# A change to a kernel

A Trainium2 kernel in raw Bass. Each change is traced through the code before it is run; then its result is given, and at the end why.

## The inputs

From the reference program:

~~~python
D_MODEL = 1024
BATCH = 1
SEQ = 256
DEPTH = 2
D_MIX = D_MODEL
GLA_HEADS = 4
GLA_DK = 64
GLA_DV = 128
GLA_QK = GLA_HEADS * GLA_DK
GLA_WIDTH = GLA_HEADS * GLA_DV
GLA_LOWRANK = 16
GLA_TAU = 16.0
GLA_CHUNK = 64
SSD_HEADS = 8
SSD_HEADDIM = 64
SSD_WIDTH = SSD_HEADS * SSD_HEADDIM
SSD_GROUPS = 2
SSD_STATE = 64
SSD_BC = SSD_GROUPS * SSD_STATE
SSD_CONV = 4
SSD_CONV_DIM = SSD_WIDTH + 2 * SSD_BC
SSD_CHUNK = 128
D_FF = 3584
N_EXPERTS = 8
TOP_K = 2
EPS = 1e-6
IN_SIZES = (GLA_QK, GLA_QK, GLA_WIDTH, GLA_WIDTH, GLA_LOWRANK,
            SSD_WIDTH, SSD_WIDTH, SSD_BC, SSD_BC, SSD_HEADS)
IN_SPLITS = [int(s) for s in np.cumsum(IN_SIZES)[:-1]]
D_IN_PROJ = int(sum(IN_SIZES))
DEPTH_2 = 1
GRID_W = 64
CTX_LEN = 256
N_MOD = 6
D_HY = 512
HY_ORDER = 2
HY_BANDS = 16
HY_EMB = 1 + 2 * HY_BANDS
HY_FFN = 64
HY_DECAY_TARGET = 1e-2
HY_FAST_PCT = 0.3
HY_SLOW_PCT = 1.5
NA_HEADS = 8
HEAD_DIM = 64
D_NA = NA_HEADS * HEAD_DIM
WIN_ROWS = 8
WIN_COLS = 16
ROPE_THETA = 10000.0
def setup_inputs(seed=0):
    out = dict(first_inputs(seed))
    for name, value in second_inputs(seed + 1).items():
        if name != "x":
            out[name + "_2"] = value
    return out
def setup_inputs(seed=0):
    import zlib
    import numpy as np
    out = dict(_drawn_inputs(seed))
    spreads = {}
    factors = {'gla_norm_w': 3.875,
     'conv_b': 3.036,
     'ssd_norm_w': 3.441,
     'norm1_g_2': 3.35,
     'b_in_2': 2.815,
     'hy_conv_b_2': 3.485,
     'hy_f1_b_2': 4.127,
     'hy_f2_b_2': 3.364,
     'hy_f3_b_2': 3.024,
     'hy_sin_freq_2': 6.095,
     'q_norm_g_2': 8.0,
     'k_norm_g_2': 22.097,
     'na_rpb_2': 64.0,
     'norm2_g_2': 8.0,
     'peer_u_2': 2.783}
    for name, (base, spread) in spreads.items():
        noise = np.random.default_rng([zlib.crc32(name.encode()), seed]).standard_normal(out[name].shape)
        drawn = base * np.exp(spread * noise) if base else spread * noise
        out[name] = jnp.asarray(drawn.astype(out[name].dtype))
    for name, factor in factors.items():
        out[name] = (out[name] * factor).astype(out[name].dtype)
    return out
~~~

## The kernel

This version passes the check below. Parts that the changes do not touch are left out, as marked.

~~~python
import math
from collections import deque
from contextlib import ExitStack
from itertools import chain
import numpy as np
import concourse.bass as bass
from concourse import mybir
ALU = mybir.AluOpType
ACT = mybir.ActivationFunctionType
AX = mybir.AxisListType
F32 = mybir.dt.float32
U32 = mybir.dt.uint32
BF16 = mybir.dt.bfloat16
I32 = mybir.dt.int32
F32R = mybir.dt.float32r
D = 1024
# ... lines 17 to 20 left out
ARENA = 22848
# ... lines 22 to 62 left out
    def mark(self, inst, name=None):
        inst.then_inc(self.sem, 1)
        self.n[self.name] += 1
        if name is not None:
            self.at[name] = self.now
        return inst
# ... lines 69 to 75 left out
        self.banks, self.emptied = banks, {}
        self.restart()
    def restart(self):
        self.n, self.held, self.bank, self.before = {}, {}, {}, {}
# ... lines 80 to 82 left out
        self.before[name], self.held[i], self.bank[name] = self.held.get(i), name, self.banks[i]
# ... lines 84 to 89 left out
        self.emptied, self.loaded, self.buf, self.slot, self.half = {}, {}, {}, {}, {}
        self.restart()
    def restart(self):
        self.n, self.order, self.held, self.before = 0, list(range(len(self.bufs))), {}, {}
# ... lines 94 to 96 left out
        self.before[name] = list(dict.fromkeys(self.held[h] for h in halves if h in self.held))
# ... lines 98 to 120 left out
    turn, had, out = deque(range(NOWN + 4)), {}, []
# ... lines 122 to 132 left out
def program(nc, T):
    with ExitStack() as ctx:
# ... lines 135 to 138 left out
        P = Count({s: sem(f"pe_{s}") for s in STAGES})
        V = Count({s: sem(f"dve_{s}") for s in STAGES})
        A = Count({s: sem(f"act_{s}") for s in STAGES})
# ... lines 142 to 145 left out
        xT = sb("xT", 2048).rearrange("p (k t) -> p k t", k=8)
# ... lines 147 to 149 left out
        selb = sb("sel", 1024)
        with ExitStack() as stage:
            hflat = stage.enter_context(nc.sbuf_tensor("h", [128, 2048], F32))[:, :]
            slots = [stage.enter_context(nc.sbuf_tensor(f"ring{i}", [128, SLOT], F32))[:, :] for i in range(NSLOT)]
            arena = stage.enter_context(nc.sbuf_tensor("arena", [128, ARENA], F32))[:, :]
# ... lines 155 to 157 left out
        hT = hflat.rearrange("p (k t) -> p k t", k=8)
# ... lines 159 to 162 left out
        psum = ctx.enter_context(nc.psum_tensor("ps", [128, 4096], F32))[:, :]
        ps = Psum([psum[:, 512 * i:512 * i + 512] for i in range(8)])
# ... lines 165 to 170 left out
        def pvc(name, i=0, n=1, rows=128):
            o = PV[name][0] + i
            return pv[0:rows, o:o + n]
# ... lines 174 to 181 left out
        def v4(x, k):
            return x.rearrange("p (k t) -> p k t", k=k)
# ... lines 184 to 190 left out
        ident, ones, bones = cst("ident"), cst("ones"), cst("bones")
        m2 = mods[:, 96:192].rearrange("p (c m) -> p c m", c=2)
        mod = [mods[:, 0:48], mods[:, 48:96], m2[:, 0, :], m2[:, 1, :]]
        scr_end = arena[:, ARENA - 3336:ARENA - 1024]
        eps, spare = small[:, 26:27], small[:, 27:28]
# ... lines 196 to 286 left out
        def second_memory():
# ... lines 288 to 303 left out
            m.scr = arena[:, buf.at - 2312:buf.at]
# ... lines 305 to 316 left out
            m.r16 = {x: hct[:, 272 + 16 * i:288 + 16 * i] for i, x in enumerate(("q", "k", "kc"))}
# ... lines 318 to 322 left out
        def peer_memory():
# ... lines 324 to 334 left out
            m.index = [buf(128).bitcast(I32) for t in range(2)]
            m.dots, m.coef = buf(256), buf(256)
            m.diag = [v4(selb[:, 512 * i:512 * i + 512], 4) for i in range(2)]
            m.waste = accb
# ... lines 339 to 344 stand in the diff
            b, had = ROWS[i]
            if b < NOWN:
                return pr.own[b], P["rows", had] if had is not None else P["tokens", 0, 1]
# ... lines 348 to 351 left out
        mx, fm, mo, se2, pr = mixer_memory(), ffn_memory(), moe_memory(), second_memory(), peer_memory()
# ... lines 353 to 372 left out
        dense_at = {u: n for n, u in enumerate(dense)}
        unit_at = {u: n for n, u in enumerate(units)}
        def cols_of(name, n=512):
            return v4(ring.buf[name][:, 0:8 * n], 8)
        def rows_of(name, n=4, cols=D):
            return v4(ring.buf[name][:, 0:n * cols], n)
        def acc(m):
            return ps.banks[m // 2][:, 256 * (m % 2):256 * (m % 2) + 256]
        def half(b, j):
            return b[:, 256 * j:256 * j + 256]
        def sp(e):
# ... lines 384 to 397 left out
            for n in range(4):
                if n == 1:
                    e.dma_start(xT, T["xT"].rearrange("p (k t) -> p k t", k=8)).then_inc(in_x[0], 16)
                for h, name in enumerate(ada0[n].names):
                    load_half(name, ada0[n].w[:, 2048 * h:2048 * h + 2048])
            for l in range(2):
# ... lines 404 to 407 left out
                for n in ("xs", "qk", "v", "z"):
                    load(("w_in", l, n), T[f"w_{n}{l}"])
                    if l == 0 and n == "xs":
                        e.dma_start(ms, T["ms"]).then_inc(in_ms[0], 16)
                        e.dma_start(selb[0:8, :], T["sel"]).then_inc(in_sel[0], 16)
# ... lines 413 to 437 left out
            e.wait_ge(*P["moe done"])
            e.wait_ge(*V["moe done"])
            e.wait_ge(*A["moe done"])
# ... lines 441 to 448 left out
            e.wait_ge(*P["norm done"])
            e.wait_ge(*V["first done"])
            e.wait_ge(*A["norm done"])
            e.dma_start(hc, T["hc"]).then_inc(in_hc[0], 16)
            e.dma_start(se2.ctxT, T["ctxT"].rearrange("(k p) t -> p k t", p=128)).then_inc(in_ctx[0], 16)
# ... lines 454 to 479 left out
            for t, k in ((0, 0), (0, 4), (1, 0), (1, 4)):
                e.wait_ge(*V["out", t, k])
                e.dma_start(T["out"][t].rearrange("p (k j) -> p k j", k=8)[:, k:k + 4, :],
                            xT[:, k:k + 4, 128 * t:128 * t + 128]).then_inc(out_stored[0], 16)
            e.wait_ge(*out_stored)
        def pe(e):
            def bank(name, among=range(8)):
                b = ps.place(name, among)
                if ps.free(name):
                    e.wait_ge(*ps.free(name))
                return b
            def summed(out, pairs):
                for i, (a, b) in enumerate(pairs):
                    last = e.matmul(out, a, b, start=(i == 0), stop=(i == len(pairs) - 1))
                return last
            def turned(b, ins):
                at = 0
                for x in ins:
                    k, m = x.shape
                    last = e.transpose(b[0:m, at:at + k], x, ident[0:k, 0:k])
                    at += k
                return last
            def three(out, xs, ws, start, stop):
                e.matmul(out, xs[0], ws[0], start=start, stop=False, skip_group_check=True)
                e.matmul(out, xs[0], ws[1], start=False, stop=False, skip_group_check=True)
                return e.matmul(out, xs[1], ws[0], start=False, stop=stop, skip_group_check=True)
# ... lines 506 to 519 left out
                    P.mark(last, (*name, m0 // 2))
            def norm_sum(name, p, among=HALF):
                if p == 0:
# ... lines 523 to 532 stand in the diff
            def summed_as(out, pairs, name):
                for i, (a, b) in enumerate(pairs):
# ... lines 535 to 546 stand in the diff
                P.stage(f"mix{l}")
                arrived(("w_in", l, "rest"))
                tile = cols_of(("w_in", l, "rest"), 280)
                b = bank(("alr", l))
                P.mark(summed_as(b[0:16, 0:256], [(tile[:, k, 264:280], hT[:, k, :]) for k in range(8)],
                                 ("hT", "norm1", l)), ("alr", l))
                b = bank(("dt", l))
                P.mark(summed(b[0:8, 0:256], [(tile[:, k, 256:264], hT[:, k, :]) for k in range(8)]), ("dt", l))
                proj(tile, 0, 2, hT, ("bc", l))
# ... lines 556 to 559 left out
                for c in range(2):
                    last = e.matmul(half(b, c), pvc(f"gla_a_w{l}", 128 * c, 128, rows=16), m.alr[0:16, :],
# ... lines 562 to 564 left out
                proj(cols_of(("w_in", l, "xs")), 0, 4, hT, ("xs", l))
                done(("w_in", l, "xs"))
                arrived(("w_in", l, "qk"))
                proj(cols_of(("w_in", l, "qk")), 0, 4, hT, ("qk", l))
# ... lines 569 to 574 left out
                for p in range(4):
                    b = bank(("cb", l, p))
                    for j in range(2):
                        h = 2 * p + j
                        last = e.matmul(half(b, j), selb[0:8, 128 * h:128 * h + 128], m.cum[0:8, :],
# ... lines 580 to 660 left out
                e.wait_ge(*V["rstd", ("osum", l)])
                for q in range(2):
                    b = bank(("onorm", l, q))
                    for j in range(2):
                        for t in range(2):
                            at = 4 * t + 2 * q + j
                            last = e.matmul(b[:, 256 * j + 128 * t:256 * j + 128 * t + 128],
                                            m.orr[:, at:at + 1].to_broadcast([128, 128]), ident, start=True, stop=True)
# ... lines 669 to 683 left out
                for n in range(2):
                    arrived(("w_out", l, n))
                    tile = cols_of(("w_out", l, n))
                    for mm in range(4 * n, 4 * n + 4):
                        c = 128 * (mm - 4 * n)
                        for k in range(4):
                            e.matmul(acc(mm), tile[:, k, c:c + 128], m.merged[:, k, :],
                                     start=(k == 0 and mm % 2 == 0), stop=False, skip_group_check=True)
                    if n == 0:
                        b = bank(("ynorm", l), HALF)
                        e.wait_ge(*A["ysq", l])
                        P.mark(summed(b[:, 0:256], [(ones, m.ysq[:, k, :]) for k in range(4)]), ("ynorm", l))
                e.wait_ge(*V["merged", l])
                for n in range(2):
                    tile = cols_of(("w_out", l, n))
                    for mm in range(4 * n, 4 * n + 4):
                        c = 128 * (mm - 4 * n)
                        for k in range(4, 8):
                            last = e.matmul(acc(mm), tile[:, k, c:c + 128], m.merged[:, k, :], start=False,
                                            stop=(k == 7), skip_group_check=True)
                        P.mark(last, ("mix", l, mm))
                        if mm % 2 and mm > 1:
# ... lines 706 to 711 stand in the diff
                    bank(("ff", i), (i,))
                def split(*unit):
                    e.wait_ge(*V["low", unit])
# ... lines 715 to 748 left out
                for m in range(8):
# ... lines 750 to 753 left out
                    P.mark(last, ("ff", m))
                    if m % 2 and m > 1:
                        norm_sum(("norm1", 1), m // 2 - 1)
# ... lines 757 to 762 stand in the diff
                b = bank("router")
                for t in range(2):
                    last = summed_as(b[:, 8 * t:8 * t + 8],
                                     [(hT[:, k, 128 * t:128 * t + 128], m.rw[:, k, :]) for k in range(8)],
                                     ("hT", "norm2", 1))
                P.mark(last, "router")
                for t in range(2):
                    for q in range(2):
                        b = bank(("htm", t, q))
                        P.mark(turned(b, [hT[:, 4 * q + k, 128 * t:128 * t + 128] for k in range(4)]),
# ... lines 773 to 776 left out
                summed(b[:, 8:16], [(ones, m.ch[:, 0:8]), (cst("tri"), m.ch[:, 8:16])])
                P.mark(summed(b[:, 16:24], [(ones, m.ch[:, 0:8]), (ones, m.ch[:, 8:16])]), "places")
            def experts(turn):
                m = mo
# ... lines 781 to 806 left out
                def down(i):
# ... lines 808 to 812 left out
                    for h in range(2):
                        high, low = (v4(p, 2) for p in split(("md", turn, i, h)))
                        for j in range(2):
                            acts = m.ath[:, 2 * h + j, :], m.atl[:, 2 * h + j, :]
                            for n in range(2):
                                c = slice(512 * n, 512 * n + 512)
                                last = three(ps.banks[3 + n], acts, (high[:, j, c], low[:, j, c]),
# ... lines 820 to 851 left out
            for l in range(2):
                P.stage(f"norm{l}")
                mixer(l)
                if l == 0:
                    dense_ffn()
# ... lines 857 to 874 stand in the diff
                        pass
            def piece(c0, i, n, rhs, ready):
                if i == 0:
# ... lines 878 to 888 left out
            def piece_tm(i, rhs, ready):
# ... lines 890 to 895 left out
                P.mark(summed(b, [(rhs[:, k, 128 * t:128 * t + 128], tile[:, k, :]) for k in range(8)]
                              + [(ones[0:1, :], pvc("bv", 0, 512, rows=1))]), ("p2", 2560, i))
# ... lines 898 to 913 left out
            pieces = [piece(c0, i, 2, hT, "hT x") for c0 in (0, 512, 1024, 1536) for i in range(2)]
            pieces += [piece(2048, i, 4, hT if i < 2 else m.ctxT, "hT x" if i < 2 else "hT ctx") for i in range(4)]
            pieces += [piece_tm(i, hT if i < 2 else m.ctxT, "hT x" if i < 2 else "hT ctx") for i in range(4)]
            fill(1)
            norm("norm_ctx")
            e.wait_ge(*in_hc)
            for i, (wname, rows) in enumerate((("f1w", 33), ("f2w", 64), ("f3w", 64))):
                b = bank(("sin", i))
                if i:
# ... lines 923 to 928 stand in the diff
            for o in range(2):
                for dr in range(2):
                    for t in range(2):
# ... lines 932 to 940 left out
                for i in range(4):
                    e.wait_ge(*A["abs", o, i])
                    last = e.matmul(b, ones, (m.tmp, m.rn)[i % 2], start=(i == 0), stop=(i == 3))
# ... lines 944 to 982 left out
            for x in ("q", "k", "kc"):
# ... lines 984 to 992 left out
                e.wait_ge(*V["rstd", ("qksum", x)])
# ... lines 994 to 1022 left out
            for i, (h, t) in enumerate(its):
                b = bank(("turn", i))
                e.wait_ge(*V["scaled", i])
# ... lines 1026 to 1044 left out
                arrived(("w_out2", n))
                proj(cols_of(("w_out2", n)), 0, 4, m.gate, ("mix2", n), pairs=None if n else "merged2")
                done(("w_out2", n))
# ... lines 1048 to 1053 stand in the diff
                    if i == 0:
                        arrived(("w_pq", h // 2))
                        bank(("pq", h), ASIDE)
                    c, out = 256 * (h % 2) + 128 * (i // 2), half(ps.bank["pq", h], i // 2)
                    for k in range(4 * (i % 2), 4 * (i % 2) + 4):
                        if h == 0:
                            e.wait_ge(*A["hT peer", k])
                        last = e.matmul(out, tile[:, k, c:c + 128], hT[:, k, :], start=(k == 0), stop=(k == 7))
# ... lines 1062 to 1075 left out
            def tokens(t):
                for q in range(2):
                    b = bank(("tokens", t, q), (4 + 2 * t + q,))
                    P.mark(turned(b, [hT[:, 4 * q + k, 128 * t:128 * t + 128] for k in range(4)]), ("tokens", t, q))
# ... lines 1080 to 1088 left out
            for g, (first, n) in enumerate(GROUPS):
# ... lines 1090 to 1099 left out
                for j in range(n):
                    i = first + j
                    rows = row_buffer(i)[0]
                    for c in range(8):
                        last = e.matmul(ps.banks[2 * t + c // 4][:, 128 * (c % 4):128 * (c % 4) + 128],
                                        rows[:, 1024 + 128 * c:1152 + 128 * c], m.diag[g % 2][:, j, :],
                                        start=(i % 128 == 0 and c % 4 == 0), stop=(i % 128 == 127),
                                        skip_group_check=True)
# ... lines 1108 to 1112 left out
        def dve(e):
            def v(inst, name=None):
                V.mark(inst, name)
                e.wait_ge(*V.now)
            def emptied(name):
                ps.emptied[name] = V.now
            def taken(name):
                e.wait_ge(*P[name])
                return ps.bank[name]
            def rstd(name, out):
# ... lines 1123 to 1140 stand in the diff
                e.wait_ge(*A["h high", k])
                v(e.scalar_tensor_tensor(fm.hl[:, k, :], fm.h[:, k, :], mod[0][:, 24 + k:25 + k],
                                         fm.hh[:, k, :].bitcast(F32), ALU.add, ALU.subtract), ("h low", k))
# ... lines 1144 to 1147 left out
            def residual(src, gate, m, name=None):
                v(e.scalar_tensor_tensor(xT[:, m, :], src, gate[:, m:m + 1], xT[:, m, :], ALU.mult, ALU.add), name)
            def ada(t):
                n = 4 // len(t.names)
                for h, name in enumerate(t.names):
# ... lines 1153 to 1155 left out
                    for m in range(n):
                        o = 4 * t.n + n * h + m
                        for s, out in zip(t.s, t.outs):
                            v(e.tensor_tensor_reduce(t.waste, tile[:, m, :], s, 1.0, pvc(t.bias, o), ALU.mult,
                                                     ALU.add, out[:, o:o + 1]))
# ... lines 1161 to 1164 left out
                    next(pieces, None)
            V.stage("ada")
            v(e.memset(eps, EPS), "eps")
# ... lines 1168 to 1174 stand in the diff
                V.stage(f"mix{l}")
                hidden = chain.from_iterable(ada(t) for t in behind[f"mix{l}"])
                b = taken(("alr", l))
                v(e.tensor_copy(m.alr[0:16, :], b[0:16, 0:256]), ("alr", l))
                emptied(("alr", l))
                v(e.tensor_scalar(m.dts[0:8, :], taken(("dt", l))[0:8, 0:256], pvc(f"dt_bias{l}", rows=8), None,
                                  ALU.add), ("dt", l))
# ... lines 1182 to 1184 left out
                for c in range(2):
                    v(e.tensor_scalar(m.la[:, c, :], half(b, c), pvc(f"gla_a_b{l}", c), None, ALU.add), ("la", l))
                emptied(("la", l))
                e.wait_ge(*A["exp abs dt", l])
                v(e.tensor_scalar(m.sp[0:8, :], m.sp[0:8, :], 1.0, None, ALU.add), ("1 + exp dt", l))
                e.wait_ge(*A["exp abs la", l])
                v(e.tensor_scalar(m.lt, m.lt, 1.0, None, ALU.add), ("1 + exp la", l))
                some(hidden, 1)
                e.wait_ge(*A["ln dt", l])
                v(e.scalar_tensor_tensor(m.dts[0:8, :], m.dts[0:8, :], 0.0, m.sp[0:8, :], ALU.max, ALU.add))
# ... lines 1195 to 1197 left out
                v(e.tensor_tensor_scan(m.cum[0:8, :], cst("scan128", rows=8), m.sp[0:8, :], 0.0, ALU.mult, ALU.add),
# ... lines 1199 to 1201 left out
                for c in range(2):
                    v(e.tensor_tensor_scan(m.la[:, c, :], cst("scan64"), m.lt[:, c, :], 0.0, ALU.mult, ALU.add),
# ... lines 1204 to 1206 left out
                def conv(k):
                    v(e.tensor_scalar(m.xc[:, k, :], m.xbc[:, k, 0:256], pvc(f"conv_w{l}", k), pvc(f"conv_b{l}", k),
                                      ALU.mult, ALU.add))
                    for j in range(1, 4):
                        v(e.scalar_tensor_tensor(m.xc[:, k, :], m.xbc[:, k, j:j + 256], pvc(f"conv_w{l}", 6 * j + k),
                                                 m.xc[:, k, :], ALU.mult, ALU.add), ("conv", l, k))
# ... lines 1213 to 1344 left out
            def dense_ffn():
                V.stage("ffn0")
                hidden = chain.from_iterable(ada(t) for t in behind["ffn0"])
                for f in range(7):
# ... lines 1349 to 1353 left out
                    for j in range(4):
                        e.wait_ge(*A["sil", f, j])
                        v(e.tensor_tensor(fm.sil[:, j, :], fm.sil[:, j, :], ps.bank["gu", f, j][:, 256:512],
# ... lines 1357 to 1368 left out
                for m in range(8):
                    e.wait_ge(*P["ff", m | 1])
                    residual(acc(m), mod[0][:, 40:48], m, ("x", "ffn", m // 2))
                    emptied(("ff", m // 2))
            def route():
                m = mo
                V.stage("moe")
# ... lines 1376 to 1388 left out
                v(e.tensor_tensor(m.ch, m.m8, m.oh, ALU.add), "chosen")
                e.wait_ge(*A["margin"])
                v(e.tensor_scalar(m.sm[:, 4:6], m.sm[:, 2:4], 1.0, None, ALU.add))
                v(e.reciprocal(m.sm[:, 4:6], m.sm[:, 4:6]))
                v(e.tensor_tensor(m.sm[:, 6:8], m.sm[:, 2:4], m.sm[:, 4:6], ALU.mult))
                for t in range(2):
                    v(e.tensor_scalar(tile(m.g8, t), tile(m.m8, t), m.sm[:, 4 + t:5 + t], None, ALU.mult))
                    v(e.scalar_tensor_tensor(tile(m.g8, t), tile(m.oh, t), m.sm[:, 6 + t:7 + t], tile(m.g8, t), ALU.mult,
                                             ALU.add))
                b = taken("places")
                v(e.scalar_tensor_tensor(m.pos, b[:, 0:16], 1.0, m.ch, ALU.add, ALU.mult))
                v(e.tensor_scalar(m.pos, m.pos, -1.0, None, ALU.add))
            def overflow():
# ... lines 1402 to 1408 stand in the diff
                v(e.tensor_tensor(ring_low[ring.half[unit]], ring.buf[unit],
                                  mo.high[unit_at[unit] % NHIGH].bitcast(F32), ALU.subtract), ("low", unit))
            def experts(turn):
                m = mo
                if turn:
                    v(e.tensor_scalar(m.pos, m.pos, -128.0, None, ALU.add))
# ... lines 1415 to 1425 left out
                def gathered(x):
                    for q in range(2):
                        c = slice(4 * q, 4 * q + 4)
                        e.wait_ge(*A["xg", turn, x, q])
                        v(e.tensor_tensor(m.xgl[x % 2][:, c, :], v4(ps.bank["xg", turn, x, q], 4),
# ... lines 1431 to 1436 left out
                def act_low(i):
                    e.wait_ge(*A["act high", turn, i])
                    v(e.tensor_tensor(m.atl, v4(ps.bank["mt", turn, i], 4), m.ath.bitcast(F32), ALU.subtract),
                      ("act low", turn, i))
                    emptied(("mt", turn, i))
                def combined(x):
                    for p in range(4):
                        b = taken(("mout", turn, x, p))
                        for j in range(2):
                            residual(half(b, j), mod[1][:, 40:48], 2 * p + j)
# ... lines 1447 to 1455 left out
                for i in range(56):
# ... lines 1457 to 1474 left out
                    v(e.tensor_tensor(m.acts[i % 2], m.acts[i % 2], ps.bank["mu", turn, i], ALU.mult), ("mact", turn, i))
                    emptied(("mu", turn, i))
                    if i < 55:
                        low("mg", i + 1, 0)
                        low("mg", i + 1, 1)
# ... lines 1480 to 1485 stand in the diff
                norm(("norm1", l), xT, pvc(f"norm1_w{l}", 0, 8), mod[l][:, 8:16], hT, scr_end, l == 0)
                mixer(l)
# ... lines 1488 to 1509 stand in the diff
                v(e.tensor_scalar(x, taken(("sin", i))[0:64, 0:256], pvc(bname, rows=64), pvc("freq", rows=64),
                                  ALU.add, ALU.mult))
                emptied(("sin", i))
                v(e.tensor_scalar(y, x, 1.0 / (2 * math.pi), 12582912.0, ALU.mult, ALU.add))
                v(e.tensor_scalar(y, y, 12582912.0, None, ALU.subtract))
                p1, p2 = 6.28125, 0.0019350051879882812
                for part in (p1, p2, 2 * math.pi - p1 - p2):
                    v(e.scalar_tensor_tensor(x, y, -part, x, ALU.mult, ALU.add))
                v(e.tensor_scalar(x, x, 3.1415925, -3.1415925, ALU.min, ALU.max), ("phase", i))
            e.wait_ge(*in_hc)
            for o in range(2):
# ... lines 1521 to 1526 left out
                v(e.reciprocal(m.rn, ps.bank["abs", o]))
                emptied(("abs", o))
                v(e.memset(m.fb[2][0:1, :], 0.0))
                for t in range(2):
                    v(e.tensor_tensor(m.tmp, m.fb[t], m.fb[2 + t], ALU.add))
# ... lines 1532 to 1539 left out
            for k in range(12):
                v(e.tensor_scalar(m.zc[:, k, :], m.zh[:, k, 0:256], pvc("hcw", k), pvc("hcb", k), ALU.mult, ALU.add))
                for j in range(1, 3):
                    v(e.scalar_tensor_tensor(m.zc[:, k, :], m.zh[:, k, j:j + 256], pvc("hcw", 12 * j + k),
                                             m.zc[:, k, :], ALU.mult, ALU.add), ("conv in", 0) if k < 4 else None)
            for o in range(2):
# ... lines 1546 to 1548 left out
                for k in range(2):
                    e.wait_ge(*P["yim", o, k])
                    br, bi = ps.bank["yre", o, k], ps.bank["yim", o, k]
                    v(e.tensor_tensor(m.yre[:, k, :], br, m.kre[o][k], ALU.mult))
                    v(e.tensor_tensor(m.tmp, bi, m.kim[o][k], ALU.mult))
                    v(e.tensor_tensor(m.yre[:, k, :], m.yre[:, k, :], m.tmp, ALU.add))
# ... lines 1555 to 1568 left out
            for x, xx, g in (("q", m.qn, "qg"), ("k", m.kn, "kg"), ("kc", m.kc, "kg")):
# ... lines 1570 to 1579 left out
                for p in range(2):
                    b = taken(("rope", x, p))
                    two, r2 = xx[:, 2 * p:2 * p + 2, :], m.rr[:, 2 * p:2 * p + 2, :]
# ... lines 1583 to 1604 left out
            def scaled(i):
# ... lines 1606 to 1608 left out
                v(e.tensor_scalar(p_, p_, m.st[:, c3 + 2:c3 + 3], None, ALU.mult), ("scaled", i))
            e.wait_ge(*ring.loaded["bias"])
# ... lines 1611 to 1682 left out
            def sums(t):
                c = slice(128 * t, 128 * t + 128)
                for k in range(8):
                    e.wait_ge(*(P["first half", t] if k < 4 else P["rows", 128 * t + 127]))
                    b = ps.banks[2 * t + k // 4][:, 128 * (k % 4):128 * (k % 4) + 128]
                    v(e.scalar_tensor_tensor(xT[:, k, c], b, mod[2][:, 40 + k:41 + k], xT[:, k, c], ALU.mult, ALU.add),
# ... lines 1689 to 1693 left out
            for j, (t, h) in enumerate(heads):
# ... lines 1695 to 1698 left out
                for g, (first, n) in enumerate(GROUPS):
                    if first // 16 != j:
                        continue
                    for i in range(first, first + n):
                        e.wait_ge(row_sems[ROWS[i][0]], row_count(i))
                        v(e.tensor_tensor_reduce(m.waste, row_buffer(i)[0][:, 0:1024], x, 1.0, 0.0, ALU.mult, ALU.add,
# ... lines 1705 to 1716 left out
        def act(e):
            def a(out, src, func, name=None, **kw):
                A.mark(e.activation(out, src, func, **kw), name)
                e.wait_ge(*A.now)
            def emptied(name):
                ps.emptied[name] = A.now
            def taken(name):
                e.wait_ge(*P[name])
                return ps.bank[name]
# ... lines 1726 to 1732 stand in the diff
                squares = v4(scratch[:, 0:2048], 8)
# ... lines 1734 to 1740 stand in the diff
                        if name == ("norm2", 0):
                            a(fm.hh[:, k, :], dst[:, k, :], ACT.Identity, ("h high", k), bias=sh[:, k:k + 1])
                        else:
                            a(dst[:, k, :], dst[:, k, :], ACT.Identity, (done, k), bias=sh[:, k:k + 1])
# ... lines 1745 to 1751 left out
            e.wait_ge(*V["eps"])
            table(ACT.Silu)
            e.wait_ge(*in_c)
            a(cond0, cond0, ACT.Silu, "silu c")
            n = CS["ones"][0] + 128
            e.dma_start(cs[:, 0:n], T["cs"][:, 0:n]).then_inc(in_ones[0], 16)
            e.dma_start(cs[:, n:NCS], T["cs"][:, n:NCS]).then_inc(in_cs[0], 16)
            def mixer(l):
# ... lines 1760 to 1763 left out
                a(m.sp[0:8, :], m.sp[0:8, :], ACT.Exp, ("exp abs dt", l), scale=-1.0)
                a(m.av[0:8, :], pvc(f"a_log{l}", rows=8), ACT.Exp, ("av", l))
# ... lines 1766 to 1769 left out
                a(m.lt, m.lt, ACT.Exp, ("exp abs la", l), scale=-1.0)
# ... lines 1771 to 1775 left out
                a(m.lt, m.la, ACT.Exp, ("exp la", l), scale=1.0 / 16)
                a(m.lm, m.la, ACT.Exp, ("exp -la", l), scale=-1.0 / 16)
# ... lines 1778 to 1782 left out
                for c in range(2):
                    for n in range(4):
                        s = slice(64 * n, 64 * n + 64)
                        a(m.ktail[:, c, s], m.la[:, c, s], ACT.Exp, ("tail exp", l), bias=m.bl[:, c, n:n + 1],
                          scale=-1.0 / 16)
# ... lines 1788 to 1806 left out
                a(m.osq, m.oT, ACT.Square, ("osq", l))
                for p in range(2):
                    a(m.gT[:, 2 * p:2 * p + 2, :], v4(taken(("g", l, p)), 2), ACT.Silu, ("g", l))
# ... lines 1810 to 1820 stand in the diff
                        dense_high("up", 0, h)
                    else:
                        expert_high("mg", 0, 0, h)
                        expert_high("mu", 0, 0, h)
            def dense_ffn():
# ... lines 1826 to 1828 left out
                table(ACT.Silu)
# ... lines 1830 to 1851 left out
                table(ACT.Sqrt)
            def route():
                m = mo
                A.stage("moe")
# ... lines 1856 to 1868 left out
            def experts(turn):
# ... lines 1870 to 1895 left out
                for i in range(56):
# ... lines 1897 to 1908 left out
                    a(m.acts[i % 2], ps.bank["mg", turn, i], ACT.Silu, ("msil", turn, i))
# ... lines 1910 to 1923 left out
                table(ACT.Sqrt)
            for l in range(2):
                A.stage(f"norm{l}")
                norm(("norm1", l), xT, lambda p: V["x", "ffn", p] if l else in_x, mod[l][:, 0:8], hT, scr_end,
                     ("hT", "norm1", l))
                table(ACT.Exp)
                mixer(l)
                norm(("norm2", l), xT, lambda p: V["x", "mix", l, p], mod[l][:, 24:32], hT if l else fm.h, scr_end,
                     ("hT", "norm2", l))
                if l:
                    e.wait_ge(*V["x", "mix", l, 3])
                    e.dma_start(accb, T["cond"][1]).then_inc(in_c2_again[0], 16)
                    table(ACT.Exp)
                if l == 0:
                    dense_ffn()
# ... lines 1939 to 1956 stand in the diff
            def biased(c0, i, dst, col):
                def f():
                    b = taken(("p2", c0, i))
                    for j in range(2):
                        k = 2 * (i % 2) + j
                        a(dst[:, k, :], half(b, j), ACT.Identity, ("p2", c0, i), bias=pvc("b_in", col + k))
# ... lines 1963 to 1974 left out
            norm("norm_ctx", m.ctxT, lambda p: in_ctx, mod[3][:, 0:8], m.ctxT, m.scr, "hT ctx")
# ... lines 1976 to 1994 left out
                emptied(("w_hy", i // 2, i % 2))
            pieces = [biased(3072 + 512 * n, i, m.gate[:, 4 * n:4 * n + 4, :], 24 + 4 * n)
                      for n in range(4) for i in range(2)]
# ... lines 1998 to 2003 stand in the diff
            for h in range(8):
                r = slice(64 * (h % 2), 64 * (h % 2) + 64)
                a(m.kcp[r, h, :], m.kc[r, h // 2, :], ACT.Copy, "kcp")
            e.wait_ge(*V["kp"])
            def context_score(i):
                a(m.sc[i % 2][:, 256:512], taken(("score", i))[:, 256:512], ACT.Copy, ("context score", i), scale=0.125)
            def weights(i):
# ... lines 2011 to 2014 left out
                a(m.pt[i % 2], m.sc[i % 2], ACT.Exp, ("weights", i), bias=m.st[:, c3:c3 + 1],
# ... lines 2016 to 2037 left out
            table(ACT.Sqrt)
            m = pr
            A.stage("peer")
            norm("norm_peer", xT, lambda p: V["x", "second", p], mod[2][:, 24:32], hT, m.scr, "hT peer")
# ... lines 2042 to 2080 left out
        def pool(e):
# ... lines 2082 to 2085 left out
            for l in range(2):
                G.stage(f"mix{l}")
                e.wait_ge(*A[("hT", "norm1", l), 7])
# ... lines 2089 to 2113 left out
        for engine in (sp, pe, dve, act, pool):
# ... lines 2115 to 2172 left out
def kernel(**x):
# ... lines 2174 to 2219 left out
    bias = x["na_rpb_2"][0][:, dr, dcx].reshape(8, 2, 128, 256).transpose(2, 1, 0, 3).reshape(128, 4096)
# ... lines 2221 to 2260 left out
~~~

## The check

Each version is built for the chip and then run in the instruction-level simulator with its race detector on. The run must end, and the outputs must be finite and agree with the reference within bounds. A version can fail by a data race, a semaphore race, a deadlock, NaN or inf, wrong values, a read of memory that it has not written, or a refusal by the build. The simulator fills memory that was never written with NaN and refuses most reads of bytes that still belong to an earlier tile. The race detector takes semaphore waits and drains, with what follows from them, as order. Queue order serves between TensorE's matmuls and transposes, except in the row-tile case below; on another engine it does not order a compute instruction's write after an earlier compute instruction's read, whatever the distance. It also counts as data races, when nothing orders them, two engines on one PSUM bank and 32-partition quadrant, reads included; two matmuls from different row tiles of one tiling mode into one bank and quadrant; and two Pool instructions in which different Q7 cores both read or both write the same 16 partitions, the cores being counted from each operand's start partition. A wait on an engine's compute instruction covers its earlier compute instructions. Most reads of SBUF or PSUM bytes last written under another tensor's name are refused, padding included.

## Change 1, to the kernel above

~~~diff
--- before.py
+++ after.py
@@ -339,6 +339,7 @@
             m.scr = arena[:, buf.at:buf.at + 2312]
             m.own = [buf(2048) for _ in range(NOWN)]
             return m
+        wsq = selb[:, 0:16].rearrange("p (k w) -> p k w", k=8)
         def row_count(i):
             return 16 * sum(b == ROWS[i][0] for b, _ in ROWS[:i + 1])
         def row_buffer(i):
@@ -523,10 +524,17 @@
                     bank(name, among)
                 e.wait_ge(*A[name, "squares", p])
                 for k in (2 * p, 2 * p + 1):
-                    last = e.matmul(ps.bank[name][:, 0:256], ones, sq_of[name][:, k, :], start=(k == 0),
-                                    stop=(k == 7), skip_group_check=True)
+                    for t in range(2):
+                        last = e.matmul(ps.bank[name][:, t:t + 1], sq_of[name][0][:, k, 128 * t:128 * t + 128],
+                                        ones[:, 0:1], start=(k == t == 0), stop=(k == 7), skip_group_check=True)
                 if p == 3:
                     P.mark(last, name)
+            def spread(name):
+                e.wait_ge(*V["rstd", name])
+                for t in range(2):
+                    last = e.matmul(ps.bank[name][:, 256 + 128 * t:384 + 128 * t],
+                                    sq_of[name][1][:, t:t + 1].to_broadcast([128, 128]), ident, start=True, stop=True)
+                P.mark(last, ("spread", name))
             def norm(name):
                 for p in range(4):
                     norm_sum(name, p, range(8))
@@ -535,12 +543,13 @@
                     e.wait_ge(*A[name, i])
                     last = e.matmul(out, a, b, start=(i == 0), stop=(i == len(pairs) - 1))
                 return last
-            sq_of = {n: v4(s[:, 0:2048], 8) for n, s in (
+            sq_of = {n: (v4(s[:, 0:2048], 8), s[:, 2048:2050]) for n, s in (
                 (("norm1", 0), scr_end), (("norm1", 1), scr_end), (("norm2", 0), scr_end), (("norm2", 1), scr_end),
-                ("final", scr_end), ("norm_x", se2.scr), ("norm_ctx", se2.scr), ("norm_peer", pr.scr))}
+                ("final", scr_end), ("norm_ctx", se2.scr), ("norm_peer", pr.scr))}
             P.stage("ada")
             e.wait_ge(*in_ones)
             norm(("norm1", 0))
+            spread(("norm1", 0))
             e.wait_ge(*in_cs)
             def mixer(l):
                 m = mx
@@ -706,6 +715,7 @@
                             norm_sum(("norm2", l), mm // 2 - 1)
                     done(("w_out", l, n))
                 norm_sum(("norm2", l), 3)
+                spread(("norm2", l))
             def dense_ffn():
                 P.stage("ffn0")
                 for i in range(4):
@@ -757,6 +767,7 @@
                 for h in range(2):
                     done(("down", 6, h))
                 norm_sum(("norm1", 1), 3)
+                spread(("norm1", 1))
             def route():
                 m = mo
                 P.stage("moe")
@@ -857,18 +868,37 @@
             route()
             experts(0)
             P.at["moe done"] = P.now
-            e.wait_ge(*V["moe done"])
-            e.wait_ge(*A["moe done"])
+            e.wait_ge(*V["flag"])
+            over = e.value_load(mo.over, min_val=0, max_val=1)
             P.stage("moe2")
-            with e.If(e.value_load(mo.over, min_val=0, max_val=1)):
+            with e.If(over):
+                e.wait_ge(*V["moe done"])
+                e.wait_ge(*A["moe done"])
                 experts(1)
             with e.Else():
+                e.wait_ge(*P["moe done"])
                 e.sem_inc(P.sem, P.n["moe2"])
             P.stage("second")
-            norm("final")
+            squares, factors = sq_of["final"]
+            b = bank("final")
+            e.wait_ge(*V["wsq"])
+            for p in range(4):
+                e.wait_ge(*A["final", "squares", p])
+                for k in (2 * p, 2 * p + 1):
+                    for t in range(2):
+                        last = e.matmul(b[:, 2 * t:2 * t + 2], squares[:, k, 128 * t:128 * t + 128], wsq[:, k, :],
+                                        start=(k == t == 0), stop=(k == 7), skip_group_check=True)
+            P.mark(last, "final")
+            m = se2
+            b = bank("norm_x")
+            for n, name in enumerate(("final", "norm_x")):
+                e.wait_ge(*V["rstd", name])
+                for t in range(2):
+                    last = e.matmul(b[:, 256 * n + 128 * t:256 * n + 128 * t + 128],
+                                    scr_end[:, 2048 + 2 * n + t:2049 + 2 * n + t].to_broadcast([128, 128]), ident,
+                                    start=True, stop=True)
+            P.mark(last, "factors")
             P.at["norm done"] = P.now
-            m = se2
-            norm("norm_x")
             def fill(n=1):
                 for _ in range(min(n, len(pieces))):
                     for _ in pieces.pop(0):
@@ -923,6 +953,8 @@
                     e.wait_ge(*A["sin", i - 1])
                 src = hcc("feats", rows=33) if i == 0 else m.ha[0:64, :]
                 P.mark(e.matmul(b[0:64, 0:256], pvc(wname, 0, 64, rows=rows), src, start=True, stop=True), ("sin", i))
+                if i == 0:
+                    spread("norm_ctx")
                 fill(1)
             arrived("f4")
             f4 = ring.buf["f4"]
@@ -1048,6 +1080,7 @@
             m = pr
             P.stage("peer")
             norm("norm_peer")
+            spread("norm_peer")
             def query(h, quarters=range(4)):
                 tile = cols_of(("w_pq", h // 2))
                 for i in quarters:
@@ -1123,18 +1156,21 @@
                 e.wait_ge(*A["root", name])
                 v(e.reciprocal(out, out), ("rstd", name))
             def norm(name, src, g, sc, dst, scratch, first=False):
-                r, gs = scratch[:, 2048:2304], scratch[:, 2304:2312]
+                gs = scratch[:, 2304:2312]
                 if sc is None:
                     v(e.tensor_copy(gs, g))
                 else:
                     v(e.scalar_tensor_tensor(gs, sc, 1.0, g, ALU.add, ALU.mult))
                 if not first:
-                    rstd(name, r)
+                    rstd(name, scratch[:, 2048:2050])
+                e.wait_ge(*P["spread", name])
+                r = ps.bank[name][:, 256:512]
                 for k in range(8):
                     v(e.scalar_tensor_tensor(dst[:, k, :], src[:, k, :], gs[:, k:k + 1], r, ALU.mult, ALU.mult),
                       ("scaled", name, k))
                     if name == ("norm2", 0) and k:
                         h_low(k - 1)
+                emptied(name)
                 if name == ("norm2", 0):
                     h_low(7)
             def h_low(k):
@@ -1168,7 +1204,7 @@
             e.wait_ge(*in_pv)
             first = chain.from_iterable(ada(t) for t in ada0[0:4])
             some(first, 13)
-            rstd(("norm1", 0), scr_end[:, 2048:2304])
+            rstd(("norm1", 0), scr_end[:, 2048:2050])
             some(first, 3)
             def mixer(l):
                 m = mx
@@ -1402,7 +1438,7 @@
                 m = mo
                 v(e.tensor_reduce(m.flag[:, 0:1], ps.bank["places"][:, 16:24], AX.X, ALU.max))
                 emptied("places")
-                v(e.tensor_scalar(m.flag[:, 1:2].bitcast(I32), m.flag[:, 0:1], 128.0, None, ALU.is_gt))
+                v(e.tensor_scalar(m.flag[:, 1:2].bitcast(I32), m.flag[:, 0:1], 128.0, None, ALU.is_gt), "flag")
             def expert_low(w, turn, i, h):
                 unit = (w, turn, i, h)
                 e.wait_ge(*A["high", unit])
@@ -1480,6 +1516,8 @@
                 low("md", 55, 0)
                 low("md", 55, 1)
                 act_low(55)
+                if turn == 0:
+                    over.append(e.value_load(m.over, min_val=0, max_val=1))
                 combined(7)
             for l in range(2):
                 V.stage(f"norm{l}")
@@ -1488,22 +1526,41 @@
                 norm(("norm2", l), xT, pvc(f"norm2_w{l}", 0, 8), mod[l][:, 32:40], hT if l else fm.h, scr_end)
                 if l == 0:
                     dense_ffn()
+            over = []
             route()
+            v(e.memset(wsq[:, :, 0], 1.0))
+            v(e.tensor_tensor(wsq[:, :, 1], pvc("final_w", 0, 8), pvc("final_w", 0, 8), ALU.mult), "wsq")
             experts(0)
             V.at["moe done"] = V.now
-            e.wait_ge(*P["moe done"])
-            e.wait_ge(*A["moe done"])
             V.stage("moe2")
-            with e.If(e.value_load(mo.over, min_val=0, max_val=1)):
+            with e.If(over.pop()):
+                e.wait_ge(*P["moe done"])
+                e.wait_ge(*A["moe done"])
                 experts(1)
             with e.Else():
                 e.sem_inc(V.sem, V.n["moe2"])
             V.at["x", "moe"] = V.now
             V.stage("second")
-            norm("final", xT, pvc("final_w", 0, 8), None, xT, scr_end)
+            r1, r2, gs = scr_end[:, 2048:2050], scr_end[:, 2050:2052], scr_end[:, 2304:2312]
+            v(e.scalar_tensor_tensor(gs, mod[2][:, 8:16], 1.0, pvc("norm1_g", 0, 8), ALU.add, ALU.mult))
+            v(e.tensor_tensor(gs, gs, pvc("final_w", 0, 8), ALU.mult))
+            rstd("final", r1)
+            v(e.tensor_tensor(r2, ps.bank["final"][:, 1:5:2], r1, ALU.mult))
+            emptied("final")
+            v(e.tensor_tensor(r2, r2, r1, ALU.mult), "second sum")
+            e.wait_ge(*A["root", "norm_x"])
+            v(e.reciprocal(r2, r2))
+            v(e.tensor_tensor(r2, r2, r1, ALU.mult), ("rstd", "norm_x"))
+            e.wait_ge(*P["factors"])
+            for k in range(8):
+                v(e.scalar_tensor_tensor(hT[:, k, :], xT[:, k, :], gs[:, k:k + 1], ps.bank["norm_x"][:, 256:512],
+                                         ALU.mult, ALU.mult), ("scaled", "norm_x", k))
+            for k in range(8):
+                v(e.scalar_tensor_tensor(xT[:, k, :], xT[:, k, :], pvc("final_w", k), ps.bank["norm_x"][:, 0:256],
+                                         ALU.mult, ALU.mult))
+            emptied("norm_x")
             V.at["first done"] = V.now
             m = se2
-            norm("norm_x", xT, pvc("norm1_g", 0, 8), mod[2][:, 8:16], hT, m.scr)
             norm("norm_ctx", m.ctxT, pvc("norm1_g", 0, 8), mod[3][:, 8:16], m.ctxT, m.scr)
             for i, bname in enumerate(("f1b", "f2b", "f3b")):
                 x, y = m.ha[0:64, :], m.hb[0:64, :]
@@ -1726,7 +1783,6 @@
             def root(name, src, n, out):
                 e.wait_ge(*P[name])
                 a(out, src, ACT.Sqrt, ("root", name), scale=1.0 / n, bias=eps)
-                emptied(name)
             def table(func):
                 a(spare, eps, func)
             def norm(name, src, ready, sh, dst, scratch, done):
@@ -1734,7 +1790,7 @@
                 for p in range(4):
                     e.wait_ge(*ready(p))
                     a(squares[:, 2 * p:2 * p + 2, :], src[:, 2 * p:2 * p + 2, :], ACT.Square, (name, "squares", p))
-                root(name, ps.bank[name][:, 0:256], D, scratch[:, 2048:2304])
+                root(name, ps.bank[name][:, 0:2], D, scratch[:, 2048:2050])
                 if sh is not None:
                     for k in range(8):
                         e.wait_ge(*V["scaled", name, k])
@@ -1810,11 +1866,13 @@
                     emptied(("g", l, p))
                     if p == 0:
                         root(("osum", l), ps.bank["osum", l][:, 0:8], 128, m.orr)
+                        emptied(("osum", l))
                         table(ACT.Silu)
                 table(ACT.Sqrt)
                 e.wait_ge(*V["y", l])
                 a(m.ysq, m.yT, ACT.Square, ("ysq", l))
                 root(("ynorm", l), ps.bank["ynorm", l][:, 0:256], 512, m.rr1)
+                emptied(("ynorm", l))
                 for h in range(2):
                     if l == 0:
                         dense_high("gate", 0, h)
@@ -1939,18 +1997,30 @@
             route()
             experts(0)
             A.at["moe done"] = A.now
-            e.wait_ge(*P["moe done"])
-            e.wait_ge(*V["moe done"])
+            e.wait_ge(*V["flag"])
+            over = e.value_load(mo.over, min_val=0, max_val=1)
+            table(ACT.Sqrt)
             A.stage("moe2")
-            with e.If(e.value_load(mo.over, min_val=0, max_val=1)):
+            with e.If(over):
+                e.wait_ge(*P["moe done"])
+                e.wait_ge(*V["moe done"])
                 experts(1)
+                e.wait_ge(*V["x", "moe"])
             with e.Else():
+                e.wait_ge(*V["moe done"])
                 e.sem_inc(A.sem, A.n["moe2"])
             A.stage("second")
-            norm("final", xT, lambda p: V["x", "moe"], None, xT, scr_end, None)
+            for p in range(4):
+                a(v4(scr_end[:, 0:2048], 8)[:, 2 * p:2 * p + 2, :], xT[:, 2 * p:2 * p + 2, :], ACT.Square,
+                  ("final", "squares", p))
+            root("final", ps.bank["final"][:, 0:4:2], D, scr_end[:, 2048:2050])
             A.at["norm done"] = A.now
             m = se2
-            norm("norm_x", xT, lambda p: V["scaled", "final", 2 * p + 1], mod[2][:, 0:8], hT, m.scr, "hT x")
+            e.wait_ge(*V["second sum"])
+            a(scr_end[:, 2050:2052], scr_end[:, 2050:2052], ACT.Sqrt, ("root", "norm_x"), scale=1.0 / D, bias=eps)
+            for k in range(8):
+                e.wait_ge(*V["scaled", "norm_x", k])
+                a(hT[:, k, :], hT[:, k, :], ACT.Identity, ("hT x", k), bias=mod[2][:, k:k + 1])
             def fill():
                 if pieces:
                     pieces.pop(0)()
@@ -1998,6 +2068,7 @@
             for x, xx in (("q", m.qn), ("k", m.kn), ("kc", m.kc)):
                 a(m.sq, xx, ACT.Square, ("qksq", x))
                 root(("qksum", x), ps.bank["qksum", x][:, 0:16], 64, m.r16[x])
+                emptied(("qksum", x))
                 fill()
             e.wait_ge(*G["kcp zero"])
             e.wait_ge(*V["normed", "kc"])
~~~

### Trace

1. Hunks in order.
- `wsq` names `selb[:, 0:16]` as [128, 8, 2].
- `norm_sum` writes token sums into columns 0:2 of the norm bank. `spread` writes columns 256:512 from two SBUF columns and `ident`. `sq_of` becomes pairs.
- `spread` calls follow norm1/0, norm2/l, norm1/1, norm_ctx (after sin 0) and norm_peer.
- PE, DVE and ACT load the overflow flag earlier, and the waits for "moe done" move into the branches.
- "final" and "norm_x" are merged: two banks, factors at scr_end columns 2048:2052.
- DVE `norm` reads its factor from PSUM and empties the bank itself. `root` loses `emptied`, which returns for osum, ynorm and qksum.

2. Is the reduction right? `matmul(out, lhsT, rhs)` gives lhsT.T @ rhs. With lhsT = squares[:, k, 128t:128t+128] and rhs = ones[:, 0:1], out is [128, 1], a sum over channels for each token. First trip k=0,t=0: `k == t == 0` is true, so the bank's written bits clear. k=0,t=1: no start; column 1's bit is clear, so it overwrites. k=3 adds in both columns. k=7 adds last. The Trainium skill's PSUM page allows exactly this: first_mm once in the bank, disjoint columns after it. Before p=3 finishes there are 16 matmuls and one mark, so `P[name]` covers all of them.

3. Is `spread` right? lhsT is `[:, t:t+1].to_broadcast([128, 128])`, K = tokens; rhs is ident. out[m, n] = f[n], for n in 0..127, at 256+128t. t=1 ends at 512, inside one bank. Both have start=True and neither accumulates, so the second clear does no harm. The mixer's `onorm` uses the same operand form, and the semantics above support it independently.

4. Who touches the norm bank, and in what order? ACT `root` waits `P[name]` and reads 0:2. DVE `rstd` waits `A["root", name]`. PE `spread` waits `V["rstd", name]`. DVE scaling waits `P["spread", name]`. No two engines are in the bank at once. `emptied(name)` sits after the eight scaled instructions, each self-waited, and in norm2/0 after `h_low(6)`, which reads SBUF only. The scaled instruction has one PSUM tensor input, within the limit of one.

5. Are all old holders still released? Printed callers of `root` outside `norm` before the change: osum, ynorm, qksum; each gains an `emptied`. "final" and "norm_x" are emptied by DVE lines. The norms are emptied in DVE `norm`. No printed name is left without a release.

6. `spread(("norm1", 0))` stands before `e.wait_ge(*in_cs)` and reads `ident`. Is ident in by then? PE has waited `in_ones`, and that DMA carries `T["cs"][:, 0:n]` with `n = CS["ones"][0] + 128`. It holds everything up to and including ones. The CS table is left out. The offset form and the order `cst("ident"), cst("ones"), cst("bones")` fit ident standing ahead of ones, which would put it in the first DMA. The printed lines do not prove it; this stays a residual risk of a race.

7. Can the blocking `spread` cycle? For norm2/l, PE stops until DVE rstd, which needs ACT root, which needs `P[name]`, already issued. `done(("w_out", l, n))` is issued before it, so the ring is free to load. For norm1/1, the `down` releases come first. For norm_ctx, PE gives the sums, then sin 0 needing in_hc, then spread. SP's hc and ctxT DMAs wait for "norm done" and "first done", none of which needs norm_ctx. DVE takes sin 0 after norm_ctx; PE's sin 0 does not need DVE first. No cycle.

8. The flag. `overflow` names its write "flag"; PE and ACT wait `V["flag"]` before `value_load`. DVE appends its load in `experts(0)` after `act_low(55)`, and its own writes are self-waited. `over = []` precedes `experts(0)`, and turn 1 appends nothing, so `over.pop()` finds one value.

9. The not-taken branch. DVE increments moe2 right after combined(7). Does an early increment release a bank in use? combined(7) waits for every `mout` of x=7, the tail of PE's work, and ACT's conversions feed that work. ACT increments only after `V["moe done"]`; PE increments only after `P["moe done"]`. So a bank whose recorded last holder is a turn-1 name emptied by ACT is not reused before DVE's turn-0 reads end. Hence PE's `bank("final")` is protected through either semaphore.

10. The taken branch. Each engine waits for the other two's "moe done" before `experts(1)`. ACT afterwards waits `V["x", "moe"]`, the full moe2 count of DVE; DVE needs nothing more from ACT there. In the other branch `V["moe done"]` covers the residual writes of xT. The squares therefore read finished xT, and scr_end is written after PE's expert reads.

11. wsq. DVE writes both columns, memset 1.0 and final_w squared, on all 128 partitions. No unwritten rows 8..127 remain in 0:16. Earlier readers are PE's cb matmuls on `selb[0:8, ...]`; DVE in `route` has waited later PE marks such as "places", so they are over. PE waits `V["wsq"]`. Later `m.diag` overlays these bytes in the peer stage, long after. Whether moe memory uses selb is in lines left out.

12. The merged arithmetic. Bank "final": t=0 columns 0,1; t=1 columns 2,3. ACT reads 0:4:2, the plain sums; DVE reads 1:5:2, columns 1 and 3, the weighted sums. r1 = 1/sqrt(S/D+eps). r2 = W·r1·r1, then sqrt(r2/D+eps), reciprocal, times r1. hT gets x·final_w·norm1_g·(1+sc)·r1·r2', which equals the norm of the normed x, eps included. ACT then adds the shift. xT is overwritten only after the eight hT instructions, with final_w and columns 0:256, which hold r1.

13. Order there. ACT waits "second sum"; DVE waits `A["root", "norm_x"]`; PE waits both rstd names; DVE waits "factors". PE indices are 2048+2n+t: 2048, 2049, 2050, 2051. "final" is emptied after its PSUM read. Its gs write at 2304:2312 touches neither the squares nor the factors. "first done" follows all uses of scr_end, so SP's DMAs are safe.

14. Weighing. No fault is shown by the printed lines. The riskiest new access is PE's early read of ident; the printed prefix DMA `in_ones` closes it if ident precedes ones, as the naming order suggests. Next is the reuse of banks after the untaken branch. The forecast is a pass, with a data race as the main alternative.

Verdict before the run: it passes the check (chance of passing: 77 in 100).

### Result

The version passed the check. It also gave the right result on a Trainium2 chip.

## Why change 1 passed

A near version failed with a data race:

~~~text
PsumBankConflict: PSUM bank conflict (core 0): PE WRITE(ps) and the earlier DVE READ(ps) both use PSUM bank 1, partitions 0-31, and nothing orders them: the earlier instruction is DVE instruction #1278 and engine PE is only synchronized with DVE instructions through #1277.
Prior Instruction I-24065 : DVE TensorTensor wait:S[dve_second]>=3 out=[dt.float32@arena_set+21562:[[22848, 128], [1, 2]]] in=[dt.float32@ps_set+513:[[4096, 128], [2, 2]], dt.float32@arena_set+21560:[[22848, 128], [1, 2]]] op=AluOpType.mult  update:S[dve_second]++1
[cut]
~~~

From that version to this one (the hunks that bear on the fault; one other is left out):

~~~diff
--- before.py
+++ after.py
@@ -891,7 +891,12 @@
             P.mark(last, "final")
             m = se2
-            bank("norm_x")
-            for name in ("final", "norm_x"):
-                spread(name)
+            b = bank("norm_x")
+            for n, name in enumerate(("final", "norm_x")):
+                e.wait_ge(*V["rstd", name])
+                for t in range(2):
+                    last = e.matmul(b[:, 256 * n + 128 * t:256 * n + 128 * t + 128],
+                                    scr_end[:, 2048 + 2 * n + t:2049 + 2 * n + t].to_broadcast([128, 128]), ident,
+                                    start=True, stop=True)
+            P.mark(last, "factors")
             P.at["norm done"] = P.now
             def fill(n=1):
@@ -1542,17 +1547,17 @@
             rstd("final", r1)
             v(e.tensor_tensor(r2, ps.bank["final"][:, 1:5:2], r1, ALU.mult))
+            emptied("final")
             v(e.tensor_tensor(r2, r2, r1, ALU.mult), "second sum")
             e.wait_ge(*A["root", "norm_x"])
             v(e.reciprocal(r2, r2))
             v(e.tensor_tensor(r2, r2, r1, ALU.mult), ("rstd", "norm_x"))
-            e.wait_ge(*P["spread", "norm_x"])
+            e.wait_ge(*P["factors"])
             for k in range(8):
                 v(e.scalar_tensor_tensor(hT[:, k, :], xT[:, k, :], gs[:, k:k + 1], ps.bank["norm_x"][:, 256:512],
                                          ALU.mult, ALU.mult), ("scaled", "norm_x", k))
+            for k in range(8):
+                v(e.scalar_tensor_tensor(xT[:, k, :], xT[:, k, :], pvc("final_w", k), ps.bank["norm_x"][:, 0:256],
+                                         ALU.mult, ALU.mult))
             emptied("norm_x")
-            for k in range(8):
-                v(e.scalar_tensor_tensor(xT[:, k, :], xT[:, k, :], pvc("final_w", k), ps.bank["final"][:, 256:512],
-                                         ALU.mult, ALU.mult))
-            emptied("final")
             V.at["first done"] = V.now
             m = se2
~~~

The easiest place to break is PE's write of the first factors. DVE marks `("rstd", "final")` and then still reads the sums with `ps.bank["final"][:, 1:5:2]`. PE waits only `V["rstd", name]`, so for n=0 its matmuls may run beside that read.

They are safe because they go into another bank: `b = bank("norm_x")`, columns 0:256, while the sums stay in "final". DVE reads norm_x only after `P["factors"]`. `emptied("final")` now stands right after the read, so a later holder of that bank waits for it.

The near version called `spread("final")`, which writes columns 256:512 of the bank that holds the sums. Its message names the pair: DVE #1278, the TensorTensor mult with input ps+513 (bank 1, column 1, step 2), against a PE write ordered only through #1277, the instruction before it. Disjoint columns do not help. The check's text and the Trainium skill's PSUM page both set the conflict by bank and 32-partition quadrant. By that page the overlap is a hazard on trn2 too (near version on a chip: not run).

The trace in hindsight. The forecast was right. Steps 12 and 13 treat the merged part. They list DVE's read of columns 1 and 3, PE's waits and the placing of `emptied`, but never ask whether PE may write the factors during that read. The separation of the banks "final" and "norm_x", the deciding fact, appears only as "two banks" in step 1. Step 14 ranks `ident` and the untaken branch above it. Step 6 rests on the left-out constant table, and step 11 leaves open the moe memory's use of `selb`; the clean run settles both doubts for the simulator. The right result on the chip is a separate piece of evidence.

To carry over. When a reduction's result is broadcast back into PSUM by the PE, list every other engine's read of the sums' bank and check that the semaphore the PE waits on covers the last of them, or that the broadcast goes to another bank; disjoint columns of one bank are not enough.
